# A change to a kernel

A Trainium2 kernel in raw Bass. Each change is traced through the code before it is run; then its result is given, and at the end why.

## The inputs

From the reference program:

~~~python
D_MODEL = 1024
BATCH = 1
SEQ = 256
DEPTH = 1
DEC_BATCH = 8
DEC_SEQ = 8
PAST_LEN = 2048
PAGE_SIZE = 128
D_MIX = D_MODEL
H_A = 4
DK_A = D_MIX // 2 // H_A
DV_A = D_MIX // 2 // H_A
H_B = 4
DV_B = D_MIX // 2 // H_B
DK_B = DV_B // 2
CONV_W = 4
CONV_CH = H_A * (2 * DK_A + DV_A)
CHUNK = 64
N_EXPERTS = 32
TOP_K = 4
D_FF = D_MODEL
SWIGLU_LIMIT = 7.0
SWIGLU_ALPHA = 1.702
MOE_BLOCK = 128
PLE_DIM = 256
EPS = 1e-6
NEG = -1e30
SPLITS = (CONV_CH, H_A * DV_A, H_A, H_A,
          H_B * DK_B, H_B * DK_B, H_B * DV_B, H_B * DV_B, H_B, H_B)
IN_W = sum(SPLITS)
kernel_name = "hymba_gdn_mlstm_moe_ple_step"
~~~

The reference program's inputs, by name, type and shape:

~~~text
x_prompt: float32 [1, 256, 1024]
x_sample: float32 [8, 8, 1024]
p_prompt: float32 [1, 1, 256, 256]
p_sample: float32 [1, 8, 8, 256]
state_conv: float32 [1, 8, 3, 1536]
state_gdn: float32 [1, 8, 4, 128, 128]
state_mlstm_c: float32 [1, 8, 4, 64, 128]
state_mlstm_n: float32 [1, 8, 4, 64]
state_mlstm_m: float32 [1, 8, 4]
norm_attn_g: float32 [1, 1024]
w_in: float32 [1, 1024, 3600]
conv_w: float32 [1, 4, 1536]
gdn_a_log: float32 [1, 4]
gdn_dt_bias: float32 [1, 4]
gdn_norm_g: float32 [1, 128]
mlstm_i_bias: float32 [1, 4]
mlstm_f_bias: float32 [1, 4]
mlstm_norm_g: float32 [1, 512]
w_out: float32 [1, 1024, 1024]
norm_moe_g: float32 [1, 1024]
router_w: float32 [1, 1024, 32]
router_b: float32 [1, 32]
expert_w_gu: float32 [1, 32, 1024, 2048]
expert_b_gu: float32 [1, 32, 2048]
expert_w_down: float32 [1, 32, 1024, 1024]
expert_b_down: float32 [1, 32, 1024]
norm_ple_g: float32 [1, 1024]
ple_gate_w: float32 [1, 1024, 1024]
ple_w: float32 [1, 256, 1024]
final_norm_g: float32 [1024]
~~~

## The kernel

This version passes the check below. Parts that the changes do not touch are left out, as marked.

~~~python
from contextlib import ExitStack
import concourse.bass as bass
from concourse import mybir
F32 = mybir.dt.float32
I32 = mybir.dt.int32
F32R = mybir.dt.float32r
ALU = mybir.AluOpType
ACT = mybir.ActivationFunctionType
AX = mybir.AxisListType.X
P = 128
D = 1024
KD = D // P
FF = 1024
H = 4
# ... lines 15 to 22 left out
ROWS = [128, 128, 64]
# ... lines 24 to 43 left out
def bc(ap, axis, n):
    v = ap.unsqueeze(axis)
    shape = list(v.shape)
    shape[axis] = n
    return v.to_broadcast(shape)
def build(nc, a, o):
    with ExitStack() as ctx:
# ... lines 51 to 53 left out
        def sem(name):
            if name not in sems:
                sems[name] = ctx.enter_context(nc.semaphore(name))
            return sems[name]
# ... lines 58 to 62 left out
        S = Sf[:, :].rearrange("p (s h v) -> p s h v", s=NSEQ, h=H)
# ... lines 64 to 66 left out
        ident = sb("ident", [P, P])
        ones = sb("ones", [P, P])
        upto = sb("upto", [P, P])
        upto_s = sb("upto_s", [64, 64])
        before = sb("before", [P, P])
# ... lines 72 to 93 left out
        igc = sb("igc", [P, 3, H])
        gcb = sb("gcb", [P, 3, 8])
# ... lines 96 to 122 left out
        MPREV, MCUM, MT, MNEW, DEN, RDEN, EINT, EMT, WL, FT = range(10)
        PB = [ctx.enter_context(nc.psum_tensor(f"bank{i}", [P, 512], F32)) for i in range(8)]
# ... lines 125 to 136 left out
        va = [take(H * (DK + 1)).rearrange("p (h v) -> p h v", h=H) for t in range(2)]
        assert at <= 4 * SLOTW
        at = 4 * SLOTW
        xcf = take(NCH * XC)
        xc = xcf.rearrange("p (c t) -> p c t", c=NCH)
        szo = take(8 * NTOK).rearrange("p (c t) -> p c t", c=8)
        lvl = take(7 * P).rearrange("p (l x) -> p l x", l=7)
        va.append(take(H * (DK + 1)).rearrange("p (h v) -> p h v", h=H))
        assert at <= NGU * SLOTW
        wbuf = [ring[:, (8 + 2 * i) * SLOTW:(10 + 2 * i) * SLOTW].rearrange("p (k n) -> p k n", k=KD) for i in range(2)]
        wo = ring[:, 8 * SLOTW:12 * SLOTW].rearrange("p (k n) -> p k n", k=KD)
        wple = ring[:, 8 * SLOTW:12 * SLOTW].rearrange("p (k n) -> p k n", k=KD)
        fgain = ring[:, 4 * SLOTW:4 * SLOTW + D]
        srow = ring[:, 10 * SLOTW:11 * SLOTW]
        xs = XS[:, :, :].rearrange("p t d -> p (t d)")
        vexp = [xs[0:64, 512 * i:512 * i + 512].rearrange("p (s v) -> p s v", s=4) for i in range(H)]
        crow = xcf[0:27, 0:NCH * P]
        scf = SC[:, :, :].rearrange("p b x -> p (b x)")
        vexp_m = [scf[0:64, 512 * i:512 * i + 512].rearrange("p (s v) -> p s v", s=4) for i in range(H)]
        def buf(i):
            return SC[:, i, :].rearrange("p (h x) -> p h x", h=H)
# ... lines 158 to 164 stand in the diff
        B_Y = [buf(6), xbuf[3], half(1, 0)]
        B_QK = [buf(7), buf(9), half(0, 1)]
        B_VB = [buf(8), buf(11), buf(13)]
        B_KBG = [None, buf(12), xbuf[4]]
        B_KD = [buf(10), buf(14), xbuf[5]]
        B_WT = [None, xbuf[0], None]
        strips = xcf[:, 0:3 * H * 280].rearrange("p (g c) -> p g c", c=280)
        def strip_rows(g):
            return strips[:, g:g + H, 24:280].rearrange("p h (s c) -> p h s c", c=32)[:, :, :, 0:LS]
        def strip(g, i):
            return strips[:, g, 24 + 32 * i - LS * (i % 4):56 + 32 * i - LS * (i % 4)]
# ... lines 176 to 185 stand in the diff
            return ap.rearrange("p h x -> p (h x)")
        B_TC = [paired(B_T[t])[:, 0:256].rearrange("p (h x) -> p h x", h=H) for t in range(2)]
        B_WC = [paired(B_T[t])[:, 256:512].rearrange("p (h x) -> p h x", h=H) for t in range(2)]
        B_YC = [paired(B_Y[t])[:, 0:256].rearrange("p (h x) -> p h x", h=H) for t in range(2)]
        HALF = [slice(0, 64), slice(64, 128)]
        identc = lvl[:, 6, 0:64]
        def proj_bank(j):
            return 4 + j % 4 if j < NCH else 6 + j % 2 if j < 19 else (2 if j % 2 else 6) if j < LATE else 0 if j == LATE else 2
        e_at = 0
        def etake(n):
            nonlocal e_at
            e_at += n
            assert e_at <= 15 * 512
            return scf[:, e_at - n:e_at]
        SEL = etake(3 * SL).rearrange("p (t s) -> p t s", t=3)
        SELG = etake(3 * P).rearrange("p (t h s) -> p t h s", t=3, h=2)
        SELT = etake(3 * P)
        xrow = etake(512)
        xg = etake(512).rearrange("p (j h s) -> p j h s", j=4, h=2)
        hS = etake(FF)
# ... lines 206 to 252 left out
        C_BANK = [4, 0, 3]
# ... lines 254 to 264 left out
        LAST_ORDER = (2, 0, 1)
        Y_ORDER = (0, 2, 1)
        Y_BANKS = [(5, 6), (3, 4), (2, 7)]
        ROUTED = {"larg": 1, "member": 2, "gates": 3, "half": 4, "tables": 5}
        TURNED = {"pT_ps": 1, "pos_ps": 2, "half_ps": 3, "half_xg": 4, "gT_ps": 5}
        TAKEN = {"pT": 1, "lexp": 2, "half": 3, "gT": 4}
        block = ctx.enter_context(nc.Block())
        @block.sync
        def _(sp):
# ... lines 274 to 277 left out
            for g, (_, c0) in enumerate(GROUPS):
# ... lines 279 to 287 left out
                if g == 0:
                    sp.dma_start(w16[:, :, 0:8], w_in[:, :, C_AB:C_AB + 8]).then_inc(sem("small_in"), 16)
                    sp.dma_start(w16[:, :, 8:16], w_in[:, :, C_IF:C_IF + 8]).then_inc(sem("small_in"), 16)
                    for i, name in enumerate(["gdn_a_log", "gdn_dt_bias", "mlstm_i_bias", "mlstm_f_bias"]):
                        sp.dma_start(bc16[:, 4 * i:4 * i + 4], a[name].to_broadcast([P, 4])).then_inc(sem("small_in"), 16)
                if g == 1:
# ... lines 294 to 296 left out
                    for s in range(NSEQ):
                        sp.dma_start(ms[LS * s:LS * s + LS, 2, MPREV, :], a["state_mlstm_m"][0, s:s + 1, :].to_broadcast([LS, H]))\
# ... lines 299 to 306 left out
                    sp.dma_start(rbias[:, :], a["router_b"].to_broadcast([P, NE])).then_inc(sem("moe_in"), 16)
# ... lines 308 to 322 left out
            sp.dma_start(o["m_p"][0], ms[0:1, 1, MNEW, :]).then_inc(sem("out"), 16)
# ... lines 324 to 344 left out
            sp.dma_start(o["m_s"][0], ms[0:LS * NSEQ:LS, 2, MNEW, :]).then_inc(sem("out"), 16)
# ... lines 346 to 374 left out
            sp.dma_start(fgain, a["final_norm_g"].rearrange("(o d) -> o d", o=1).to_broadcast([P, D])).then_inc(sem("fgain_in"), 16)
# ... lines 376 to 386 left out
        def _(pool):
            n = [0]
            def link(ins):
                n[0] += 1
                ins.then_inc(sem("pool_chain"), 1)
                pool.wait_ge(sem("pool_chain"), n[0])
# ... lines 393 to 397 left out
            fill(ident[:], 0.0)
            keep(ident[:], [[-1, P]], 0, 1, 1.0, ALU.not_equal)
            fill(nst[:], 1.0)
            nc.gpsimd.memset(ones[:], 1.0).then_inc(sem("consts"), 1)
# ... lines 402 to 410 left out
            fill(gcb[:], 0.0)
# ... lines 412 to 415 left out
            def rsqrt(ready, count, done, out, in_):
# ... lines 417 to 419 left out
                nc.gpsimd.tensor_tensor(out, in_, e.to_broadcast(sh), ALU.pow).then_inc(sem(done), 1)
# ... lines 421 to 459 left out
            link(nc.gpsimd.tensor_tensor(identc, ident[:, 0:64], ident[:, 64:128], ALU.add))
# ... lines 461 to 488 left out
        def _(pe):
            mm = nc.tensor.matmul
            turn = nc.tensor.transpose
            def bank(b, R, h, w):
                return PB[b][0:R, h * P:h * P + w]
            pe.wait_ge(sem("consts"), CONSTS["consts0"])
            def turn_state_rows():
                pe.wait_ge(sem("rows_in"), 16 * 2)
                for c in range(NCH):
                    turn(PB[1][:, 24 * c:24 * c + 24], srow[0:24, c * P:c * P + P], ident[0:24, 0:24])
            def turn_bias_rows():
                for c in range(16):
                    last = turn(PB[2][:, NE * c:NE * c + NE], srow[32:64, spread(c, 4)], ident[32:64, 32:64])
                last.then_inc(sem("rows_used"), 1)
            def turn_x(t):
                R = ROWS[t]
                pe.wait_ge(sem("xs"), t + 1)
                for hb in range(2):
# ... lines 507 to 509 left out
                    for k in range(4):
                        c = 4 * hb + k
                        last = turn(PB[4 + i % 2][:, k * P:k * P + R], XS[0:R, t, c * P:c * P + P], ident[0:R, 0:R])
                    last.then_inc(sem("xsT"), 1)
            def turn_rows_x(t, banks, added=None):
                R = ROWS[t]
                for hb in range(2):
                    if added is not None:
                        pe.wait_ge(sem("x1"), added + hb)
                    for k in range(4):
                        c = 4 * hb + k
                        last = turn(PB[banks[hb]][:, k * P:k * P + R], X[0:R, t, c * P:c * P + P], ident[0:R, 0:R])
# ... lines 522 to 524 left out
            turn(PB[0][:, 0:77], prow[:, :], ident[0:77, 0:77]).then_inc(sem("pcolT"), 1)
# ... lines 526 to 565 left out
            def norm_pair(p):
                if p == 0:
                    pe.wait_ge(sem("rows_out"), 2)
                for i in (2 * p, 2 * p + 1):
# ... lines 570 to 572 left out
                    mm(PB[1 + i % 2][:, 0:NTOK], ones[:], SC[:, 4 + i % 2, 0:NTOK], start=True, stop=True).then_inc(sem("nrm"), 1)
# ... lines 574 to 582 left out
            pe.wait_ge(sem("consts"), CONSTS["consts2"])
            for t in range(3):
                R = ROWS[t]
                mm(PB[0][0:R, 8 * t:8 * t + 8], upto[:] if t < 2 else upto_s[:], gl8[0:R, t, :], start=True, stop=True)
                mm(PB[0][0:R, 32 + 8 * t:40 + 8 * t], ones[:] if t < 2 else seg_s[:], gl8[0:R, t, :], start=True, stop=True)
            mm(PB[0][:, 64:128], ones[0:64, :], glx[:].rearrange("p s g -> p (s g)"), start=True, stop=True)\
                .then_inc(sem("cum"), 1)
            fill(2 * KD)
            norm_pair(0)
            fill(2 * KD)
            norm_pair(1)
            fill(2 * KD)
            norm_pair(2)
            fill(2 * KD)
            norm_pair(3)
            fill(2 * KD)
            pe.wait_ge(sem("cnew"), 1)
            pe.wait_ge(sem("proj_out"), NCH)
            for c in range(NCH):
                turn(bank(3 + c // 4, 27, c % 4, P), SC[:, 14, 27 * c:27 * c + 27], ident[:]).then_inc(sem("cnewT"), 1)
            fill(KD)
# ... lines 604 to 611 stand in the diff
                for h in range(H):
                    last = mm(bank(2, R, h, R), qkv[:, 4 + h, tk], qkv[:, h, tk], start=True, stop=True)
                last.then_inc(sem("kqv_ps"), 1)
                for h in range(H):
                    last = turn(bank(3, R, h, P), qkv[:, 4 + h, tk], ident[:])
                last.then_inc(sem("kqv_ps"), 1)
                for h in range(H):
                    last = turn(bank(4, R, h, P), qkv[:, 8 + h, tk], ident[:])
                last.then_inc(sem("kqv_ps"), 1)
            def turn_decay(t):
                R = ROWS[t]
                pe.wait_ge(sem("P1"), t + 1)
                for h in range(H):
                    last = turn(bank(5, R, h, R), B_P1[t][0:R, h, 0:R], ident[0:R, 0:R])
                last.then_inc(sem("A_ps"), 1)
            def halves(b, c0, lhs, rhs):
                for h in range(H):
                    for p in HALF:
                        last = mm(PB[b][p, c0 + 64 * h:c0 + 64 * h + 64], lhs(h, p), rhs(h, p), start=True, stop=True, skip_group_check=True)
                return last
            def invert_y(t, l, b):
# ... lines 633 to 635 left out
                                  start=True, stop=True, skip_group_check=True)
                elif l == 0:
                    last = halves(b, 0, lambda h, p: B_A[t][p, h, p], lambda h, p: ident[p, p])
                else:
                    last = halves(b, 0, lambda h, p: B_A[t][p, h, p], lambda h, p: B_WC[t][p, h, :])
                last.then_inc(sem("Y_ps"), 1)
            def invert_tw(t, l, b):
                if l == LH + 1:
                    for h in range(H):
                        last = mm(PB[b][0:64, 64 * h:64 * h + 64], B_TC[t][0:64, h, :], B_YC[t][0:64, h, :],
                                  start=True, stop=True, skip_group_check=True)
                elif l == 0:
                    last = halves(b, 0, lambda h, p: B_YC[t][p, h, :], lambda h, p: ident[p, p])
                else:
                    halves(b, 0, lambda h, p: B_YC[t][p, h, :], lambda h, p: B_TC[t][p, h, :])
                    last = halves(b, 256, lambda h, p: B_TC[t][p, h, :], lambda h, p: B_YC[t][p, h, :])
                last.then_inc(sem("TW_ps"), 1)
            def sample_step(n):
                tk = slice(256, 320)
                def out(j, h):
                    return PB[7][0:64, 256 * j + 64 * h:256 * j + 64 * h + 64]
# ... lines 657 to 664 stand in the diff
                    for h in range(H):
                        turn(out(0, h), B_P1[2][0:64, h, :], ident[0:64, 0:64])
                    for h in range(H):
                        last = mm(out(1, h), qkv[:, 4 + h, tk], qkv[:, h, tk], start=True, stop=True)
                elif n in (3, 4):
                    for h in range(H):
                        last = turn(bank(7, 64, h, P), qkv[:, (4 if n == 3 else 8) + h, tk], ident[:])
                else:
                    l, second = divmod(n - 5, 2)
                    for h in range(H):
                        Tl = ident[0:64, 0:64] if l == 0 else B_T[2][0:64, h, :]
                        if not second:
                            last = mm(out(0, h), B_A[2][0:64, h, :], ident[0:64, 0:64] if l == 0 else B_W[2][0:64, h, :],
                                      start=True, stop=True)
                        else:
                            if l < 2:
                                last = mm(out(0, h), B_Y[2][0:64, h, :], Tl, start=True, stop=True)
                            if l > 0:
                                last = mm(out(1, h), Tl, B_Y[2][0:64, h, :], start=True, stop=True)
                last.then_inc(sem("inv2_ps"), 1)
            pe.wait_ge(sem("cum_out"), 1)
# ... lines 686 to 733 left out
            def gdn_u(t):
# ... lines 735 to 740 left out
                if t > 0:
                    for h in range(H):
                        last = mm(bank(2, P, h, R), B_KBG[t][0:R, h, :], B_W[t][0:R, h, 0:R], start=True, stop=True)
                    last.then_inc(sem("wT_ps"), 1)
            def gdn_state_prompt():
                pe.wait_ge(sem("wT"), 1)
                pe.wait_ge(sem("Sp_done"), 1)
                for h in range(H):
                    mm(bank(1, P, h, P), B_WT[1][:, h, :], Sp[:, h, :], start=False, stop=True, skip_group_check=True)
                for h in range(H):
                    last = mm(bank(3, P, h, P), qkv[:, h, P:2 * P], Sp[:, h, :], start=True, stop=True)
# ... lines 752 to 765 left out
            def gdn_o(t):
                R = ROWS[t]
                pe.wait_ge(sem("vnew"), t + 1)
                for h in range(H):
                    last = mm(bank(2, R, h, P), B_QK[t][0:R, h, 0:R], B_VN[t][0:R, h, :], start=True, stop=True)
                last.then_inc(sem("o_ps"), 1)
                if t < 2:
                    if t == 1:
                        pe.wait_ge(sem("old_q"), 1)
                    for h in range(H):
                        last = mm(bank(3, P, h, P), B_KD[t][0:R, h, :], B_VN[t][0:R, h, :], start=True, stop=True)
                    last.then_inc(sem("dS_ps"), 1)
            def gdn_state_update(h):
                pe.wait_ge(sem("vx"), h + 1)
                if h == 1:
                    pe.wait_ge(sem("nums"), 3)
                if h > 1:
                    pe.wait_ge(sem("Ss_done"), h - 1)
                for n in range(2):
                    last = mm(PB[S_BANKS[h][n]][:, :], B_KD[2][32 * n:32 * n + 32, h, :], vexp[h][32 * n:32 * n + 32, :, :],
                              start=True, stop=True)
                last.then_inc(sem("dS_ps"), 1)
            def gdn_turn(t):
                R = ROWS[t]
                pe.wait_ge(sem("on"), t + 1)
                for h in range(H):
                    last = turn(bank(1 if t < 2 else 3, P, h, R), B_ON[t][0:R, h, :], ident[0:R, 0:R])
# ... lines 793 to 800 stand in the diff
                for q in range(2):
                    last = turn(bank(6, R, q, P), kp[:, q, tk], ident[:])
                last.then_inc(sem("kb_ps"), 1)
            def m_old_state_sample():
                pe.wait_ge(sem("C_in"), 32)
                pe.wait_ge(sem("strips"), 2)
                pe.wait_ge(sem("wT"), 2)
                for q in range(2):
                    for j in range(4):
                        for hh in range(2):
                            for g in range(2):
                                i = 4 * g + j
                                last = mm(PB[1][64 * hh + 32 * g:64 * hh + 32 * g + 32, 129 * q:129 * q + 129],
                                          strip(2 * H + 2 * q + hh, i), Cs[:, i, q, :], start=(j == 0), stop=(j == 3),
                                          skip_group_check=True)
                last.then_inc(sem("qC_ps"), 1)
            def m_last_max(t):
                pe.wait_ge(sem("mt"), t + 1)
                mm(PB[7][0:ROWS[t], 0:H], lastr[:] if t < 2 else lastr_s[:], ms[0:ROWS[t], t, MT, :], start=True, stop=True)\
                    .then_inc(sem("mnew_ps"), 1)
            def m_turn_scores(t):
                R = ROWS[t]
                pe.wait_ge(sem("s"), t + 1)
                for h in range(H):
                    last = turn(bank(5, R, h, R), M_S[0:R, h, 0:R], ident[0:R, 0:R])
                last.then_inc(sem("sT_ps"), 1)
            def m_num(t):
# ... lines 828 to 830 left out
                for h in range(H):
                    last = mm(PB[4 + 3 * (h // 2)][0:R, 129 * (h % 2):129 * (h % 2) + 129], M_ST[0:R, h, 0:R], va[t][0:R, h, :],
                              start=True, stop=True)
                last.then_inc(sem("num_ps"), 1)
            def m_old_state(t):
                pe.wait_ge(sem("kw"), t + 1)
# ... lines 837 to 841 left out
            def m_update(t):
                pe.wait_ge(sem("nums"), t + 1)
                for q in range(2):
                    for hh in range(2):
                        last = mm(PB[4][:, 129 * q:129 * q + 129], M_KW[:, 2 * q + hh, :], va[t][:, 2 * q + hh, :],
                                  start=(hh == 0), stop=(hh == 1))
                last.then_inc(sem("dC_ps"), 1)
            def m_forget_sample():
                pe.wait_ge(sem("fx"), 1)
                mm(PB[6][:, 0:NSEQ * H], ones[0:64, :], fx[:].rearrange("p s h -> p (s h)"), start=True, stop=True)\
                    .then_inc(sem("ft_ps"), 1)
            def m_update_sample(q, hh):
                pe.wait_ge(sem("vx"), H + q + 1)
                pe.wait_ge(sem("Ss_done"), 3 + q)
                for n in range(2):
                    last = mm(PB[CS_BANKS[q][n]][:, :], M_KW[32 * n:32 * n + 32, 2 * q + hh, :], vexp_m[2 * q + hh][32 * n:32 * n + 32, :, :],
# ... lines 858 to 860 left out
            def m_sums_sample():
                for i in range(4):
                    last = mm(PB[3][:, NTOK + NSEQ * (i // 2):NTOK + NSEQ * (i // 2) + NSEQ], M_KW[0:64, i, :], inds[:, :],
                              start=(i % 2 == 0), stop=(i % 2 == 1), skip_group_check=True)
                last.then_inc(sem("dC_ps"), 1)
            def m_turn(t):
                R = ROWS[t]
                pe.wait_ge(sem("hn"), t + 1)
                for h in range(H):
                    last = turn(bank(7, P, h, R), M_ON[t][0:R, h, :], ident[0:R, 0:R])
# ... lines 871 to 932 left out
            for t in range(3):
                R = ROWS[t]
                for k in range(2):
                    last = turn(PB[PT_BANKS[k]][:, OFF[t]:OFF[t] + R], ptk[0:R, t, P * k:P * k + P], ident[0:R, 0:R])
# ... lines 937 to 977 left out
            mm(PB[6][:, POS + NE:POS + 4 * NE], ones[:, :], bc(mem[:, 0, :], 1, 3), start=True, stop=False, skip_group_check=True)
            mm(PB[6][:, POS:POS + NE], before[:, :], mem[:, 0, :], start=False, stop=True, skip_group_check=True)
            mm(PB[6][:, POS + NE:POS + 2 * NE], before[:, :], mem[:, 1, :], start=False, stop=True, skip_group_check=True)
            mm(PB[6][:, POS + 2 * NE:POS + 4 * NE], ones[:, :], bc(mem[:, 1, :], 1, 2), start=False, stop=False, skip_group_check=True)
            mm(PB[6][:, POS + 2 * NE:POS + 3 * NE], before[0:64, :], mem[0:64, 2, :], start=False, stop=True, skip_group_check=True)
            mm(PB[6][:, POS + 3 * NE:POS + 4 * NE], ones[0:64, :], mem[0:64, 2, :], start=False, stop=True, skip_group_check=True)\
# ... lines 984 to 995 left out
            def turn_rows(b):
                pe.wait_ge(sem("xrow"), b + 1)
                for j in range(4):
                    last = turn(PB[7][:, P * j:P * j + P], xrow[:, spread(j, 2)], ident[:, :])
                last.then_inc(sem("xg_ps"), 1)
            def turn_select(b, bank):
                pe.wait_ge(sem("selg"), b + 1)
                for t in range(3):
                    last = turn(PB[bank][:, P * t:P * t + P], SELG[:, t, :, :].rearrange("p h s -> p (h s)"), ident[:, :])
# ... lines 1005 to 1011 left out
            def turn_half(i):
                if i:
                    pe.wait_ge(sem("xrow"), 1)
                else:
                    pe.wait_ge(sem("taken"), TAKEN["half"])
                for j in (2 * i, 2 * i + 1):
                    last = turn(PB[2 if i else 7][:, P * j:P * j + P], xrow[:, spread(j, 2)], ident[:, :])
# ... lines 1019 to 1073 left out
            def turn_hidden(b):
# ... lines 1075 to 1077 left out
                for m in range(KD):
                    last = turn(PB[2 + m // 4][:, P * (m % 4):P * (m % 4) + P], hS[:, spread(m, 4)], ident[:, :])
# ... lines 1080 to 1084 left out
            def turn_gates():
                pe.wait_ge(sem("gate4"), 1)
                turn(PB[2][0:2 * NSEQ, NTOK:NTOK + P], nrow[:, :, :].rearrange("p s q -> p (s q)"), ident[:])
                for t in range(3):
                    last = turn(PB[2][:, OFF[t]:OFF[t] + ROWS[t]], gate4[0:ROWS[t], t, :, :].rearrange("p g e -> p (g e)"), ident[0:ROWS[t], 0:ROWS[t]])
# ... lines 1090 to 1114 left out
            pe.wait_ge(sem("routed"), ROUTED["half"])
# ... lines 1116 to 1208 left out
        def _(act):
            A = nc.scalar.activation
            n = [0]
            def link(ins):
                n[0] += 1
                ins.then_inc(sem("act_chain"), 1)
                act.wait_ge(sem("act_chain"), n[0])
# ... lines 1216 to 1225 left out
            link(A(XS[:, 0, 0:1], ones[:, 0:1], ACT.Square))
# ... lines 1227 to 1242 left out
            A(z8[:].rearrange("p t g -> p (t g)"), z8[:].rearrange("p t g -> p (t g)"), ACT.Ln, bias=ones[:, 0:1])\
# ... lines 1244 to 1293 left out
            def decay(t):
                R = ROWS[t]
                act.wait_ge(sem("edarg"), t + 1)
                A(B_ED[t][0:R, :, 0:R], B_ED[t][0:R, :, 0:R], ACT.Exp).then_inc(sem("ed"), 1)
            for j in range(LATE):
                if j == 18:
                    act.wait_ge(sem("rows_stored"), 32)
                if 18 <= j <= 21:
                    ins = A(strips[:, 3 * (j - 18):3 * (j - 17), :].rearrange("p g c -> p (g c)"), ones[:, 0:1].to_broadcast([P, 3 * 280]),
# ... lines 1303 to 1331 left out
            def ps(b, R, w):
                return PB[b][0:R, :].rearrange("p (h x) -> p h x", h=H)[:, :, 0:w]
            def take_weights(t):
                act.wait_ge(sem("wT_ps"), t)
                if t == 1:
                    A(B_WT[1][:, :, :], ps(2, P, P), ACT.Copy, scale=-1.0).then_inc(sem("wT"), 1)
                else:
                    A(strip_rows(H), ps(2, P, 64).rearrange("p h (s i) -> p h s i", i=LS), ACT.Copy, scale=-1.0).then_inc(sem("wT"), 1)
            def take_values(t):
# ... lines 1341 to 1345 left out
                src = ps(1, R, P) if t < 2 else PB[3][64:128, :].rearrange("p (h x) -> p h x", h=H)
                A(B_VN[t][0:R, :, :], src, ACT.Copy).then_inc(sem("vnew"), 1)
            def take_scores(t):
                R = ROWS[t]
                act.wait_ge(sem("sT_ps"), t + 1)
                A(M_ST[0:R, :, 0:R], ps(5, R, R), ACT.Copy).then_inc(sem("sT"), 1)
            def decay_scores(t):
# ... lines 1353 to 1355 left out
                A(M_P[0:R, :, 0:R], M_P[0:R, :, 0:R], ACT.Exp).then_inc(sem("pexp"), 1)
# ... lines 1357 to 1363 left out
            A(Sp, ps(3, P, P), ACT.Copy).then_inc(sem("Sp_done"), 1)
# ... lines 1365 to 1421 left out
            def take_select(b, bank):
                act.wait_ge(sem("selT_ps"), b + 1)
                A(SELT, PB[bank][:, 0:3 * P], ACT.Copy).then_inc(sem("selT"), 1)
# ... lines 1425 to 1491 left out
        def _(dve):
            V = nc.vector
            n = [0]
            def link(ins):
                n[0] += 1
                ins.then_inc(sem("dve_chain"), 1)
                dve.wait_ge(sem("dve_chain"), n[0])
            def tell(ins, name, by=1):
                ins.then_inc(sem(name), by)
# ... lines 1501 to 1522 left out
            tell(V.tensor_reduce(stack[:, :], ident[:, :].rearrange("p (g e) -> p e g", g=4), AX, ALU.add), "g16_part")
# ... lines 1524 to 1537 left out
            V.tensor_tensor(igc[:, :, :], g16[:, :, 8:12], bc(bc16[:, 8:12], 1, 3), ALU.add)
# ... lines 1539 to 1558 left out
            for i in range(12):
                if i == 2:
                    dve.wait_ge(sem("cum"), 1)
                    for dst, c in ((gcb, 0), (gto, 32)):
# ... lines 1563 to 1565 left out
                    V.tensor_copy(ex[:, :, 0:4], gcb[:, :, 0:4])
                    V.tensor_tensor(ex[:, :, 4:8], gto[:, :, 0:4], gcb[:, :, 0:4], ALU.subtract)
                    V.tensor_tensor(igc[:, :, :], igc[:, :, :], gcb[:, :, 4:8], ALU.subtract)
                    tell(V.tensor_copy(ex[:, :, 8:12], gto[:, :, 0:4]), "exarg")
                if i in (7, 9, 11):
                    unit_length((i - 7) // 2)
                ch = (4 + i) if i < 4 else (i - 4 if i < 8 else i)
                dve.wait_ge(sem("proj_out"), i + 1)
                if i >= 2:
                    dve.wait_ge(sem("silu"), i - 1)
                acc = scf[:, 512 * (i % 2):512 * (i % 2) + L]
                for w in range(CW):
                    tap = pcol[:, 24 + 12 * w + ch:25 + 12 * w + ch]
                    if w == 0:
                        ins = V.tensor_scalar(acc, xc[:, ch, 0:L], tap, None, ALU.mult)
                    else:
                        ins = V.scalar_tensor_tensor(acc, xc[:, ch, w:w + L], tap, acc, ALU.mult, ALU.add)
                    if w < CW - 1:
                        link(ins)
                tell(ins, "conv")
            new = SC[:, 14, 0:27 * NCH].rearrange("p (c r) -> p c r", c=NCH)
            V.tensor_copy(new[:, :, 0:3], xc[:, :, TP:TP + 3])
            tell(V.tensor_copy(new[:, :, 3:27].rearrange("p c (s w) -> p c s w", w=3),
                               xc[:, :, XCW:XC].rearrange("p c (s x) -> p c s x", s=NSEQ)[:, :, :, LS:XCS]), "cnew")
            unit_length(3)
            dve.wait_ge(sem("expx"), 2)
# ... lines 1592 to 1606 stand in the diff
                link(V.tensor_tensor(B_ED[t][0:R, :, 0:R], Rps, bc(gcb[0:R, t, 0:4], 2, R), ALU.subtract))
                tell(V.tensor_tensor(B_ED[t][0:R, :, 0:R], B_ED[t][0:R, :, 0:R], bc(nU, 1, H), ALU.add), "edarg")
                dve.wait_ge(sem("kqv_ps"), 4 * t + 3)
                if t > 0:
                    V.tensor_tensor(B_KBG[t][0:R, :, :], ps(3, P), bc(kco[0:R, t, :], 2, P), ALU.mult)
                V.tensor_tensor(B_KD[t][0:R, :, :], ps(3, P), bc(ex[0:R, t, 4:8], 2, P), ALU.mult)
                dve.wait_ge(sem("kqv_ps"), 4 * t + 4)
                V.tensor_tensor(B_VB[t][0:R, :, :], ps(4, P), bc(beta[0:R, t, :], 2, P), ALU.mult)
                dve.wait_ge(sem("ed"), t + 1)
                dve.wait_ge(sem("kqv_ps"), 4 * t + 1)
                link(V.tensor_tensor(B_P1[t][0:R, :, 0:R], ps(1, R), B_ED[t][0:R, :, 0:R], ALU.mult))
# ... lines 1618 to 1625 stand in the diff
                return PB[b][p, 256 * j:256 * j + 256].rearrange("p (h x) -> p h x", h=H)
            def invert_y(t, l, n, b):
                dve.wait_ge(sem("Y_ps"), n)
                if l == LH + 1:
                    tell(V.tensor_copy(B_YC[t][0:64, :, :], half_bank(b, 0, HALF[0])), "Y")
                else:
                    tell(V.tensor_tensor(B_YC[t], half_bank(b, 0), bc(lvl[:, l, 0:64], 1, H), ALU.mult), "Y")
            def invert_tw(t, l, n, b):
                if l == 0:
                    dve.wait_ge(sem("Y"), n)
                    V.tensor_tensor(B_WC[t], bc(identc, 1, H), B_YC[t], ALU.subtract)
                dve.wait_ge(sem("TW_ps"), n)
                if l == LH + 1:
                    tell(V.tensor_scalar(B_W[t][0:64, :, 64:128], half_bank(b, 0, HALF[0]), -1.0, None, ALU.mult), "TW")
                    return
                ins = V.tensor_tensor(B_TC[t], bc(identc, 1, H) if l == 0 else B_TC[t], half_bank(b, 0), ALU.subtract)
                if l == LH:
                    for p in HALF:
                        ins = V.tensor_tensor(B_W[t][p, :, p], B_WC[t][p, :, :], half_bank(b, 1, p), ALU.subtract)
                elif l > 0:
                    ins = V.tensor_tensor(B_WC[t], B_WC[t], half_bank(b, 1), ALU.subtract)
                tell(ins, "TW")
            def sample_step(step):
# ... lines 1649 to 1651 left out
                if step == 1:
                    link(V.tensor_tensor(B_ED[2][0:64, :, :], z[0], bc(gcb[0:64, 2, 0:4], 2, 64), ALU.subtract))
                    tell(V.tensor_tensor(B_ED[2][0:64, :, :], B_ED[2][0:64, :, :], bc(negU_s[:], 1, H), ALU.add), "edarg")
                    dve.wait_ge(sem("ed"), 3)
                    link(V.tensor_tensor(B_P1[2][0:64, :, :], z[1], B_ED[2][0:64, :, :], ALU.mult))
                    ins = V.tensor_tensor(B_P1[2][0:64, :, :], B_P1[2][0:64, :, :], bc(before[0:64, 0:64], 1, H), ALU.mult)
                elif step == 2:
                    V.tensor_tensor(B_QK[2][0:64, :, :], z[1], B_ED[2][0:64, :, :], ALU.mult)
                    ins = V.tensor_tensor(B_A[2][0:64, :, :], z[0], bc(beta[0:64, 2, :], 2, 64), ALU.mult)
                elif step == 3:
                    V.tensor_tensor(B_KBG[2][0:64, :, :], wide, bc(kco[0:64, 2, :], 2, P), ALU.mult)
                    ins = V.tensor_tensor(B_KD[2][0:64, :, :], wide, bc(ex[0:64, 2, 4:8], 2, P), ALU.mult)
                elif step == 4:
                    ins = V.tensor_tensor(B_VB[2][0:64, :, :], wide, bc(beta[0:64, 2, :], 2, P), ALU.mult)
                else:
                    l, second = divmod(step - 5, 2)
                    if not second:
                        ins = V.tensor_tensor(B_Y[2][0:64, :, :], z[0], bc(lvl[0:64, l, 0:64], 1, H), ALU.mult)
                    else:
                        old = [bc(ident[0:64, 0:64], 1, H)] * 2 if l == 0 else [B_T[2][0:64, :, :], B_W[2][0:64, :, :]]
                        if l < 2:
                            V.tensor_tensor(B_T[2][0:64, :, :], old[0], z[0], ALU.subtract)
                        ins = V.tensor_tensor(B_W[2][0:64, :, :], old[1], B_Y[2][0:64, :, :] if l == 0 else z[1], ALU.subtract)
# ... lines 1675 to 1681 stand in the diff
                if l < 5:
                    sample_step(2 * l + 1)
                for t in range(2):
                    invert_tw(t, l, 2 * l + t + 1, 3 * t + 1)
                if l < 5:
                    sample_step(2 * l + 2)
            def ps(b, R, w):
                return PB[b][0:R, :].rearrange("p (h x) -> p h x", h=H)[:, :, 0:w]
            def mv(t, i):
                return ms[0:ROWS[t], t, i, :]
            def moments(t, i, src):
                R = ROWS[t]
                link(V.tensor_tensor(SQ[0:R, :, :], src, src, ALU.mult))
                link(V.tensor_reduce(st[0:R, t, i, :], SQ[0:R, :, :], AX, ALU.add))
                tell(V.tensor_scalar(st[0:R, t, i, :], st[0:R, t, i, :], 1.0 / DK, EPS, ALU.mult, ALU.add), "hms")
            def normed(t, i, src, out, name):
                R = ROWS[t]
                dve.wait_ge(sem("hrs"), 2 * t + i + 1)
                tell(V.tensor_tensor(out[0:R, :, :], src[0:R, :, :], bc(ms[0:R, t, 10 + i, :], 2, DK), ALU.mult), name)
            def mix(t, i, b):
                R = ROWS[t]
# ... lines 1703 to 1707 left out
                tell(V.tensor_tensor(xT[:, 4 * i:4 * i + 4, tk], ps(b, P, R), szo[:, 4 * i:4 * i + 4, tk], ALU.mult), "mix")
            def gdn_old(t):
                R = ROWS[t]
                dve.wait_ge(sem("wqS_ps"), t)
                link(V.tensor_tensor(B_O[t][0:R, :, :], ps(3, R, P), bc(ex[0:R, t, 0:4], 2, P), ALU.mult))
                V.nop().then_inc(sem("old_q"), 1)
            def gdn_out(t):
                R = ROWS[t]
                dve.wait_ge(sem("o_ps"), t + 1)
                if t == 0:
                    link(V.tensor_copy(B_O[t][0:R, :, :], ps(2, R, P)))
                else:
                    link(V.tensor_tensor(B_O[t][0:R, :, :], B_O[t][0:R, :, :], ps(2, R, P), ALU.add))
            def gdn_state(t):
                dve.wait_ge(sem("Sp_done"), 1)
                link(V.tensor_tensor(Sp, Sp, bc(ex[:, 1, 8:12], 2, DK), ALU.mult))
                dve.wait_ge(sem("dS_ps"), 2)
                tell(V.tensor_tensor(Sp, Sp, ps(3, P, P), ALU.add), "Sp_done")
            def gdn_spread(h):
                tell(V.tensor_tensor(vexp[h][:, :, :], bc(B_VN[2][0:64, h, :], 1, 4), bc(inds4[:, :], 2, DK), ALU.mult), "vx")
            def gdn_add(h):
                dve.wait_ge(sem("decayed"), h + 1)
# ... lines 1730 to 1740 stand in the diff
                R = ROWS[t]
                nL = negL[:] if t < 2 else negL_s[:]
                dve.wait_ge(sem("C_ps"), t + 1)
                Cps = PB[C_BANK[t]][0:R, 0:4 * R].rearrange("p (h x) -> p h x", h=H)
                link(V.tensor_tensor(M_P[0:R, :, 0:R], Cps, bc(nL, 1, H), ALU.add))
                link(V.tensor_reduce(mv(t, MCUM), M_P[0:R, :, 0:R], AX, ALU.max))
                link(V.tensor_tensor(mv(t, MCUM), mv(t, MCUM), mv(t, MPREV), ALU.max))
                tell(V.tensor_tensor(mv(t, MT), gcb[0:R, t, 4:8], mv(t, MCUM), ALU.add), "mt")
                V.tensor_tensor(M_P[0:R, :, 0:R], M_P[0:R, :, 0:R], bc(mv(t, MCUM), 2, R), ALU.subtract)
                link(V.tensor_tensor(mv(t, EINT), mv(t, MPREV), mv(t, MCUM), ALU.subtract))
                dve.wait_ge(sem("mt"), t + 1)
                tell(V.tensor_scalar(mv(t, EMT), mv(t, MT), -1.0, None, ALU.mult), "marg")
            def m_scores(t):
                R = ROWS[t]
                dve.wait_ge(sem("pexp"), t + 1)
                dve.wait_ge(sem("qkb_ps"), t + 1)
                tell(V.tensor_tensor(M_S[0:R, :, 0:R], ps(5, R, R), M_P[0:R, :, 0:R], ALU.mult), "s")
            def m_weights(t):
                R = ROWS[t]
                dve.wait_ge(sem("mnew_ps"), t + 1)
                tell(V.tensor_copy(mv(t, MNEW), PB[7][0:R, 0:H]), "mnew")
                dve.wait_ge(sem("mnew"), t + 1)
                V.tensor_tensor(mv(t, WL), igc[0:R, t, :], mv(t, MNEW), ALU.subtract)
                link(V.tensor_tensor(mv(t, FT), mv(t, MPREV), mv(t, MNEW), ALU.subtract))
                tell(V.tensor_tensor(ms[0:R, t, WL:FT + 1, :], ms[0:R, t, WL:FT + 1, :], bc(gto[0:R, t, 4:8], 1, 2), ALU.add), "warg")
            def m_keys(t):
                R = ROWS[t]
                if t == 0:
                    link(V.memset(M_KW[:, :, :], 0.0))
                dve.wait_ge(sem("wexp"), t + 1)
                dve.wait_ge(sem("kb_ps"), t + 1)
                for hh in range(2):
                    ins = V.tensor_tensor(M_KW[0:R, hh::2, 64 * hh:64 * hh + 64],
                                          PB[6][0:R, 0:256].rearrange("p (q x) -> p q x", q=2)[:, :, 64 * hh:64 * hh + 64],
                                          bc(ms[0:R, t, WL, hh::2], 2, DQ), ALU.mult)
                tell(ins, "kw")
            def m_out(t):
# ... lines 1778 to 1800 left out
                link(V.scalar_tensor_tensor(mv(t, DEN), M_NUM[0:R, :, DK], -1.0, M_NUM[0:R, :, DK], ALU.mult, ALU.max))
                link(V.tensor_tensor(mv(t, DEN), mv(t, DEN), mv(t, EMT), ALU.max))
                link(V.reciprocal(mv(t, RDEN), mv(t, DEN)))
                link(V.tensor_tensor(M_N[0:R, :, :], M_NUM[0:R, :, 0:DK], bc(mv(t, RDEN), 2, DK), ALU.mult))
                moments(t, 1, M_N[0:R, :, :])
            def m_state(t):
                src = PB[4][:, 0:258].rearrange("p (q v) -> p q v", q=2)
                V.tensor_copy(ftp[0:64, 0, :], ms[0:64, 1, FT, 0::2])
                link(V.tensor_copy(ftp[64:128, 0, :], ms[64:128, 1, FT, 1::2]))
                dve.wait_ge(sem("Cp_done"), 1)
                link(V.tensor_tensor(Cp, Cp, bc(ftp[:, 0, :], 2, DK + 1), ALU.mult))
                dve.wait_ge(sem("dC_ps"), 2)
                tell(V.tensor_tensor(Cp, Cp, src, ALU.add), "Cp_done")
            def m_spread(q):
                for hh in range(2):
                    ins = V.tensor_tensor(vexp_m[2 * q + hh][:, :, :], bc(va[2][0:64, 2 * q + hh, 0:DK], 1, 4), bc(inds4[:, :], 2, DK), ALU.mult)
                tell(ins, "vx")
            def m_add(q):
                dve.wait_ge(sem("decayed"), H + q + 1)
                dve.wait_ge(sem("dC_ps"), 3 + q)
                for n in range(2):
                    ins = V.tensor_tensor(Cs[:, 4 * n:4 * n + 4, q, 0:DK], Cs[:, 4 * n:4 * n + 4, q, 0:DK],
                                          PB[CS_BANKS[q][n]][:, :].rearrange("p (s v) -> p s v", s=4), ALU.add)
                tell(ins, "Cs_done")
            def m_add_sums():
                dve.wait_ge(sem("decayed"), H + 2)
# ... lines 1827 to 1833 stand in the diff
            moments(0, 0, B_O[0][:, :, :])
# ... lines 1835 to 1841 stand in the diff
            normed(0, 1, M_N, M_ON[0], "hn")
            m_max(1)
            mix(0, 1, 7)
            gdn_old(1)
            m_scores(1)
            gdn_out(1)
            moments(1, 0, B_O[1][:, :, :])
            m_weights(1)
# ... lines 1850 to 1856 stand in the diff
            m_state(1)
            normed(1, 1, M_N, M_ON[1], "hn")
            m_max(2)
            mix(1, 1, 7)
            m_scores(2)
            m_weights(2)
            m_keys(2)
            tell(V.tensor_tensor(fx[:, :, :], bc(ms[0:64, 2, FT, :], 1, NSEQ), bc(lasts[:, :], 2, H), ALU.mult), "fx")
            gdn_old(2)
            gdn_out(2)
            moments(2, 0, B_O[2][0:64, :, :])
            gdn_spread(0)
            add_attention(0, 1)
            normed(2, 0, B_O[2], B_ON[2], "on")
            m_out(2)
            dve.wait_ge(sem("ft_ps"), 1)
            for hh in range(2):
                ins = V.tensor_copy(ftp[64 * hh:64 * hh + 64, :, :],
                                    PB[6][64 * hh:64 * hh + 64, 0:NSEQ * H].rearrange("p (s h) -> p s h", h=H)[:, :, hh::2])
            tell(ins, "fx")
            mix(2, 0, 3)
# ... lines 1878 to 1896 left out
            for m2 in range(2):
                dst = X[0:64, 2, 512 * m2:512 * m2 + 512]
                tell(V.tensor_tensor(dst, dst, PB[7][64 * m2:64 * m2 + 64, :], ALU.add), "x1")
# ... lines 1900 to 1921 left out
            for t in range(3):
                ins = V.tensor_tensor_scan(INC[:, t, :], ones[:, 0:NE], EQ[:, t, :], 0.0, ALU.mult, ALU.add)
# ... lines 1924 to 1976 left out
            def hidden(b, out):
                e = b if type(b) is int else dve.value_load(etab[0:1, bass.ds(b, 1)], min_val=0, max_val=NE - 1)
                def biased(dst, h, c0):
                    for i in range(2):
                        ins = V.tensor_tensor(dst[:, 4 * i:4 * i + 4, :],
                                              PB[2 + i][:, :].rearrange("p (k h s) -> p k h s", k=4, h=2)[:, :, h, :],
                                              bgu[:, c0 + 4 * i:c0 + 4 * i + 4, bass.ds(e, 1)].to_broadcast([P, 4, SL]), ALU.add)
# ... lines 1984 to 2027 left out
            link(V.tensor_tensor_scan(cum, ones[:, 0:NE], nov, 0.0, ALU.mult, ALU.add))
# ... lines 2029 to 2086 left out
            for i in range(6):
                t, m2 = LAST_ORDER[i // 2], i % 2
                R = ROWS[t]
                dve.wait_ge(sem("gate"), i + 1)
                dve.wait_ge(sem("pw"), 2 * t + m2 + 1)
                link(V.tensor_tensor(gsc[i % 2][0:R, :], gsc[i % 2][0:R, :], pw[t][0:R, 512 * m2:512 * m2 + 512], ALU.mult))
                dst = X[0:R, t, 512 * m2:512 * m2 + 512]
# ... lines 2094 to 2103 left out
            for m2 in range(2):
                cols = slice(512 * m2, 512 * m2 + 512)
# ... lines 2106 to 2130 left out
~~~

## The check

Each version is built for the chip and then run in the instruction-level simulator with its race detector on. The run must end, and the outputs must be finite and agree with the reference within bounds. A version can fail by a data race, a semaphore race, a deadlock, NaN or inf, wrong values, a read of memory that it has not written, or a refusal by the build. The simulator fills memory that was never written with NaN and refuses most reads of bytes that still belong to an earlier tile.

## Change 1, to the kernel above

~~~diff
--- before.py
+++ after.py
@@ -158,7 +158,7 @@
         xbuf = [xs[:, 512 * i:512 * i + 512].rearrange("p (h x) -> p h x", h=H) for i in range(6)]
         def half(i, j):
             return SC[:, i, 256 * j:256 * j + 256].rearrange("p (h x) -> p h x", h=H)
-        B_DG, B_ED, B_P1, SQ = [buf(0), buf(15), half(2, 0)], [buf(1), buf(1), half(1, 0)], [buf(2), buf(2), half(2, 1)], buf(1)
+        B_ED, B_P1, SQ = [buf(1), buf(1), half(1, 0)], [buf(2), buf(2), half(2, 1)], buf(1)
         B_A = [buf(3), xbuf[0], half(2, 0)]
         B_T = [buf(4), xbuf[1], half(2, 1)]
         B_W = [buf(5), xbuf[2], half(0, 0)]
@@ -176,10 +176,9 @@
         B_VN = [xbuf[3], xbuf[3], buf(2)]
         B_O = [xbuf[1], xbuf[1], buf(11)]
         B_ON = [buf(2), buf(2), buf(9)]
-        M_DG, M_P, M_S, M_ST, M_KW = buf(15), buf(4), buf(6), buf(3), buf(5)
+        M_P, M_S, M_ST, M_KW = buf(4), buf(6), buf(3), buf(5)
         M_NUM = scf[:, 7 * 512:7 * 512 + H * 129].rearrange("p (h v) -> p h v", h=H)
         M_N, M_ON = buf(10), [xbuf[2], xbuf[2], buf(6)]
-        DIAG = {"gdn0": 1, "gdn1": 2, "gdn2": 3, "m0": 4, "m1": 5, "m2": 6}
         NLV = [7, 7, 3]
         LH = 5
         def paired(ap):
@@ -604,8 +603,11 @@
             def prepare(t):
                 R, o0 = ROWS[t], OFF[t]
                 tk = slice(o0, o0 + R)
-                pe.wait_ge(sem("diag"), DIAG[f"gdn{t}"])
-                mm(PB[0][0:R, 0:4 * R], ones[0:R, 0:R], B_DG[t][0:R, :, 0:R], start=True, stop=True).then_inc(sem("R_ps"), 1)
+                if t > 0:
+                    pe.wait_ge(sem("edarg"), t)
+                for h in range(H):
+                    last = turn(bank(0, R, h, R), gcb[0:R, t, h:h + 1].to_broadcast([R, R]), ident[0:R, 0:R])
+                last.then_inc(sem("R_ps"), 1)
                 for h in range(H):
                     last = mm(bank(1, R, h, R), qkv[:, 4 + h, tk], qkv[:, 4 + h, tk], start=True, stop=True)
                 last.then_inc(sem("kqv_ps"), 1)
@@ -657,8 +659,8 @@
                 if n > 1:
                     pe.wait_ge(sem("inv2"), n - 1)
                 if n == 1:
-                    pe.wait_ge(sem("diag"), DIAG["gdn2"])
-                    mm(PB[7][0:64, 0:256], ones[0:64, 0:64], B_DG[2][0:64, :, :], start=True, stop=True)
+                    for h in range(H):
+                        turn(out(0, h), gcb[0:64, 2, h:h + 1].to_broadcast([64, 64]), ident[0:64, 0:64])
                     for h in range(H):
                         last = mm(out(1, h), qkv[:, 4 + h, tk], qkv[:, 4 + h, tk], start=True, stop=True)
                 elif n == 2:
@@ -793,8 +795,11 @@
                 last.then_inc(sem("mixT_ps"), 1)
             def m_scores(t):
                 R, tk = ROWS[t], slice(OFF[t], OFF[t] + ROWS[t])
-                pe.wait_ge(sem("diag"), DIAG[f"m{t}"])
-                mm(PB[C_BANK[t]][0:R, 0:4 * R], ones[0:R, 0:R], M_DG[0:R, :, 0:R], start=True, stop=True).then_inc(sem("C_ps"), 1)
+                for h in range(H):
+                    last = turn(PB[C_BANK[t]][0:R, R * h:R * h + R], igc[0:R, t, h:h + 1].to_broadcast([R, R]), ident[0:R, 0:R])
+                last.then_inc(sem("C_ps"), 1)
+                if t > 0:
+                    pe.wait_ge(sem("kw"), t)
                 for h in range(H):
                     last = mm(bank(5, R, h, R), qm[:, h, tk], kp[:, h // 2, tk], start=True, stop=True)
                 last.then_inc(sem("qkb_ps"), 1)
@@ -1592,15 +1597,11 @@
             link(V.tensor_tensor(kco[:, :, :], beta[:, :, :], ex[:, :, 0:4], ALU.mult))
             V.nop().then_inc(sem("cum_out"), 1)
             dve.wait_ge(sem("qkn"), 8)
-            def decay_diag(t):
-                tell(V.tensor_tensor(B_DG[t][:, :, :], bc(ident[:, :], 1, H), bc(gcb[:, t, 0:4], 2, P), ALU.mult), "diag")
             def prepare(t):
                 R = ROWS[t]
                 nU = negU[:] if t < 2 else negU_s[:]
                 def ps(b, w):
                     return PB[b][0:R, :].rearrange("p (h x) -> p h x", h=H)[:, :, 0:w]
-                if t == 0:
-                    decay_diag(0)
                 V.memset(B_W[t][64:128, :, 0:64], 0.0)
                 dve.wait_ge(sem("R_ps"), t + 1)
                 Rps = PB[0][0:R, 0:4 * R].rearrange("p (h x) -> p h x", h=H)
@@ -1618,8 +1619,6 @@
                 tell(V.tensor_tensor(B_P1[t][0:R, :, 0:R], B_P1[t][0:R, :, 0:R], bc(before[0:R, 0:R], 1, H), ALU.mult), "P1")
                 dve.wait_ge(sem("kqv_ps"), 4 * t + 2)
                 V.tensor_tensor(B_QK[t][0:R, :, 0:R], ps(2, R), B_ED[t][0:R, :, 0:R], ALU.mult)
-                if t == 0:
-                    decay_diag(1)
                 dve.wait_ge(sem("A_ps"), t + 1)
                 tell(V.tensor_tensor(B_A[t][0:R, :, 0:R], ps(5, R), bc(beta[0:R, t, :], 2, R), ALU.mult), "A")
             def half_bank(b, j, p=slice(0, P)):
@@ -1675,7 +1674,6 @@
                 tell(ins, "inv2")
             prepare(0)
             prepare(1)
-            tell(V.tensor_tensor(B_DG[2][0:64, :, :], bc(ident[0:64, 0:64], 1, H), bc(gcb[0:64, 2, 0:4], 2, 64), ALU.mult), "diag")
             for l in range(7):
                 for t in range(2):
                     invert_y(t, l, 2 * l + t + 1, 3 * t)
@@ -1730,11 +1728,9 @@
                 dve.wait_ge(sem("dS_ps"), 2 + h + 1)
                 V.tensor_tensor(S[:, 0:4, h, :], S[:, 0:4, h, :], ps(S_BANKS[h][0], P, P), ALU.add)
                 tell(V.tensor_tensor(S[:, 4:8, h, :], S[:, 4:8, h, :], ps(S_BANKS[h][1], P, P), ALU.add), "Ss_done")
-            def m_diag(t):
-                R = ROWS[t]
-                tell(V.tensor_tensor(M_DG[0:R, :, 0:R], bc(ident[0:R, 0:R], 1, H), bc(igc[0:R, t, :], 2, R), ALU.mult), "diag")
+            def m_previous(t):
                 if t == 1:
-                    V.tensor_copy(mv(1, MPREV), mv(0, MNEW))
+                    link(V.tensor_copy(mv(1, MPREV), mv(0, MNEW)))
                 if t == 2:
                     dve.wait_ge(sem("S_in"), 16 + 16 * NSEQ)
             def m_max(t):
@@ -1827,7 +1823,6 @@
                 dve.wait_ge(sem("dC_ps"), 5)
                 tell(V.tensor_tensor(nrow[:, :, :], Cs[:, :, :, DK],
                                      PB[3][:, NTOK:NTOK + 2 * NSEQ].rearrange("p (q s) -> p s q", q=2), ALU.add), "Cs_done")
-            m_diag(0)
             m_max(0)
             gdn_out(0)
             m_scores(0)
@@ -1835,7 +1830,7 @@
             m_weights(0)
             m_keys(0)
             normed(0, 0, B_O[0], B_ON[0], "on")
-            m_diag(1)
+            m_previous(1)
             mix(0, 0, 1)
             m_out(0)
             dve.wait_ge(sem("wT_ps"), 1)
@@ -1850,7 +1845,7 @@
             gdn_state(1)
             m_keys(1)
             normed(1, 0, B_O[1], B_ON[1], "on")
-            m_diag(2)
+            m_previous(2)
             mix(1, 0, 1)
             m_out(1)
             add_attention(0, 0)
~~~

### Trace

1. The hunks, in order.
 - `B_DG`, `M_DG` and the `DIAG` table go. They used buf(0), buf(15) and half(2,0).
 - PE `prepare(t)`: the `diag` wait and the ones-by-diagonal matmul into bank 0 become `edarg >= t` for t > 0 and four transposes of a broadcast `gcb` column.
 - PE `sample_step(1)`: the same exchange, into bank 7 columns 0:256, with no wait of its own.
 - PE `m_scores(t)`: four transposes of `igc` into `C_BANK[t]` (4, 0, 3), then `kw >= t` for t > 0 before banks 5 and 6 are written.
 - DVE: `decay_diag`, the third gdn diagonal and `m_diag` go. `m_previous` keeps the MPREV copy, now linked, and the `S_in` wait. `m_diag(0)` has no successor.

2. Values. The old product gives out[i,j] = sum over k of diag(g)[k,j] = g[j]. The transpose input is in[p,x] = g[p], so out[x,p] = g[p]. The two agree. For `prepare`, R is 128, so `bank(0, R, h, R)` is columns 128h to 128h+127, and `Rps` reads 0:512 as four blocks of 128. In `sample_step`, `out(0, h)` is 64h, and z[0] is read as four blocks there. In `m_scores(2)`, `R * h` gives 0, 64, 128, 192 and `Cps` reads 0:256. All layouts match.

3. Is the operand legal? `gcb[0:R, t, h:h+1].to_broadcast([R, R])` is a PE read from SBUF with one row per partition and free step 0. The Trainium skill, on TensorE, puts the fast weight load's column step in a range from -1,023 to 1,024, which contains 0. The output is fp32 in PSUM, at most 128 columns per instruction and inside one bank. The allocation lines of `gcb` and `igc` name no dtype, as those of `ident` do not, so the types agree.

4. Do four transposes in one bank harm each other? The PSUM page says `first_mm` clears bits, not data, and nothing accumulates on these columns. In bank 7, `out(1, h)` follows with `start=True, stop=True` on columns 256 and up. The first blocks' data stays.

5. Who writes `gcb` and `igc` before the PE reads them? `fill(gcb[:], 0.0)` on Pool comes first, then the DVE copies at i == 2, and `igc` is reduced by `gcb[:, :, 4:8]` there as well. Later on the same in-order engine come the linked `kco` and `V.nop().then_inc(sem("cum_out"), 1)`. The PE has `pe.wait_ge(sem("cum_out"), 1)` after its helper definitions and before the unprinted calls. That wait closes the read for all three tiles. It also closes the reuse of bank 0 against the DVE copies out of the cumulative sums.

6. Bank 0 at t = 1. The old guard, diag 2, came after the DVE read of `Rps`. In the new code the DVE reads `Rps` in a linked `tensor_tensor` and only then issues the op that tells `edarg`. `edarg >= 1` therefore means the t = 0 read is complete. The value 1 cannot come from another tile, because the t = 1 increment needs `R_ps >= 2`, which the PE has not yet sent. Closed.

7. The removed diag 1 wait also implied `dve.wait_ge(sem("qkn"), 8)`, since `decay_diag(0)` comes after that wait on the DVE. Does the PE still know that q and k are normalised when it multiplies `qkv[:, 4 + h, tk]`? The PE lines after `cum_out` are left out, so no printed line gives or denies a wait on `qkn`. The separate `cum_out` wait would have been redundant if diag 1 alone had guarded the calls, so explicit waits there are plausible. This stays open.

8. Bank 7 at sample step 1. The old diag 3 followed `prepare(1)` on the DVE. The first inversion product of tile 1 consumes `B_A[1]`, whose `A` increment is the last op of `prepare(1)`. The DVE consumes `invert_y` for both tiles before `sample_step(1)`, which suggests the PE is past A = 2 by then. Earlier bank 7 readers (among them those of projections 13, 15, 17) lie in unprinted lines. Nothing printed shows a hazard.

9. `m_scores(0)` on bank 4. The DVE's last reader of the inversion in bank 4 is `invert_tw(1, 6, 14, 4)`; the old diag 4 followed it. The new code has no wait of its own before the turns. If the PE has already waited for `TW >= 14`, as the gdn_u weights of tile 1 require, it is closed. The place of the call is left out. This is a possible race, not an established one.

10. `m_scores(1)` on bank 0: its last printed DVE reader is `invert_y(0, ...)`, and the dependent TW product needs Y first. Tile 0's scores use bank 4, so they do not interfere. Bank 5 was last read by ACT through `sT`, which neither diag 5 nor `kw` covered; the numerator product reads `M_ST`. Bank 6 holds `kb`, read by `m_keys(0)`; the reader's own increment is `kw` 1, and the PE now waits for exactly that before it writes bank 6. Closed.

11. `m_scores(2)` on bank 3: `gdn_state(1)` reads dS there, and the old diag 6 came after it. The `kw >= 2` wait stands after the turns into bank 3, so it does not guard them. `gdn_turn(1)` waits `on >= 2` and `m_old_state(1)` waits `kw >= 2`; both increments follow `gdn_state(1)` on the DVE. Either call placed before `m_scores(2)` closes it, and the DVE order (`on` 2, mix, `m_out(1)`, then `m_max(2)`) points that way. The PE call order is unprinted.

12. Could a new wait deadlock? `edarg` 1 precedes the old diag 2 on the DVE; `kw` 1 precedes diag 5 and `kw` 2 precedes diag 6. Each new wait is met no later than the one it replaces. The new `link` in `m_previous(1)` waits only on its own copy. It orders MPREV before `m_max(1)`, and `mv(0, MNEW)` was already waited for by `mnew >= 1`.

13. Removed buffers: no printed line still names `B_DG`, `M_DG`, `DIAG` or `diag`. Nothing else moves into buf(0), buf(15) or half(2,0), so no new overlap in SBUF arises.

14. Weighing. Values, shapes, operands and the two added waits hold. The riskiest new access is the transpose into `C_BANK[t]`, bank 4 for tile 0 and bank 3 for tile 2, followed by the q/k reads of `prepare(0)`. The likely closing lines are the waits on `on` and `kw` in `gdn_turn` and `m_old_state`, and unprinted waits for tile 0. A pass is forecast, with a data race on PSUM or `qkv` as the main alternative.

Verdict before the run: it passes the check (chance of passing: 66 in 100).

### Result

The version failed with a data race.

~~~text
PsumBankConflict: PSUM bank conflict (core 0): PE WRITE(bank2) and the earlier DVE READ(bank2) both use PSUM bank 2, partitions 0-31, and nothing orders them: the earlier instruction is DVE instruction #110 and engine PE is only synchronized with DVE instructions through #109.
Prior Instruction I-3733 : DVE TensorTensor wait:S[kqv_ps]>=2 out=[dt.float32@SC_set+3584:[[8192, 128], [1, 512]]] in=[dt.float32@bank2_set:[[512, 128], [1, 512]], dt.float32@SC_set+512:[[8192, 128], [1, 512]]] op=AluOpType.mult 
Current Instruction I-836 :  PE Matmult out=[dt.float32@bank2_set:[[512, 128], [1, 128]]] in=[dt.float32@ring_set+128:[[24576, 128], [1, 128]], dt.float32@ring_set+1408:[[24576, 128], [1, 128]]] start_tensor_calc=True stop_tensor_calc=True tile_size=(128, 128) tile_position=(0, 0) 
~~~

## Trying a fix

`I-836` is `prepare(1)`'s first q/k product: its operands at 128 and 1408 are `qkv` channels 0 and 4 from token 128. The DVE read, #110, is `prepare(0)`'s `B_QK[0]` product (`SC` offset 3584). It follows the `P1` increment, through which (#109) the PE is synchronized. The removed `diag` 2 came after that read; its replacement, `edarg` 1, comes before it. The repair needs a DVE increment after the read: `A` 1, the next one, covers bank 0 too. The `A_ps` it needs comes from `turn_decay(0)`, evidently already issued. Other removed `diag` waits lost later DVE reads likewise. `TW` 14, `kw` before the `C_BANK` turns and `A` 2 restore printed order for banks 4, 0, 3 and 7; whether left-out waits already cover these is unknown.

~~~diff
--- before.py
+++ after.py
@@ -605,5 +605,5 @@
                 tk = slice(o0, o0 + R)
                 if t > 0:
-                    pe.wait_ge(sem("edarg"), t)
+                    pe.wait_ge(sem("A"), t)
                 for h in range(H):
                     last = turn(bank(0, R, h, R), gcb[0:R, t, h:h + 1].to_broadcast([R, R]), ident[0:R, 0:R])
@@ -660,4 +660,5 @@
                     pe.wait_ge(sem("inv2"), n - 1)
                 if n == 1:
+                    pe.wait_ge(sem("A"), 2)
                     for h in range(H):
                         turn(out(0, h), gcb[0:64, 2, h:h + 1].to_broadcast([64, 64]), ident[0:64, 0:64])
@@ -796,9 +797,11 @@
             def m_scores(t):
                 R, tk = ROWS[t], slice(OFF[t], OFF[t] + ROWS[t])
+                if t == 0:
+                    pe.wait_ge(sem("TW"), 14)
+                else:
+                    pe.wait_ge(sem("kw"), t)
                 for h in range(H):
                     last = turn(PB[C_BANK[t]][0:R, R * h:R * h + R], igc[0:R, t, h:h + 1].to_broadcast([R, R]), ident[0:R, 0:R])
                 last.then_inc(sem("C_ps"), 1)
-                if t > 0:
-                    pe.wait_ge(sem("kw"), t)
                 for h in range(H):
                     last = mm(bank(5, R, h, R), qm[:, h, tk], kp[:, h // 2, tk], start=True, stop=True)
~~~

`A` 1 follows the `B_QK[0]` read on the DVE, so bank 2 is free when `prepare(1)` writes it. `A` 2, `TW` 14 and each `kw` precede the `diag` increments once awaited at the same places, so those waits cannot add a deadlock. For `A` 1 the risk is the unprinted call order: `turn_decay(0)` must come before `prepare(1)`, which #109 supports. A later fault hidden by this one remains possible, but a pass is likelier. Chance of passing: 86 in 100.

The patched version passed the check.

The pass confirms that the `A` wait orders the reported pair; the patched version was not run on a chip. It gives more order than needed: the bank 0 turns needed only `edarg`, and `A` 1 also holds them behind the DVE reads of banks 2 and 5. No run shows that the other three waits are needed. For "restore printed order for banks 4, 0, 3 and 7": no earlier DVE read of bank 7 is printed.

## Why change 1 failed

The rule comes from the message and the code: where two engines use one PSUM bank and quadrant, something must order them, here the PE write after the earlier DVE read. An increment vouches only for what its in-order engine has done or waited for up to it. Before the change `decay_diag(1)` stood behind every bank read that `prepare(1)` relied on.

By the PSUM page, a TensorE write beside a VectorE read of one bank and quadrant raises `PSUM_COLLISION` and can spoil data. An overlap on a chip would do harm (not run).

The trace in hindsight. Step 6 is right about bank 0 but stopped early. It asked what `edarg >= 1` covers for bank 0 only, although the removed wait stood before every product of `prepare(1)`, banks 1 to 4. No step visited bank 2. Walking the DVE `prepare(0)` after `"edarg"` shows the reads of banks 3, 4 and 1 ahead of `"P1"`, and the bank 2 read after it, with no increment of its own.

Step 12 noted that each new wait is met no later than the old one, but used this only against deadlock; being met earlier is the danger. Step 14's claim that the added waits hold is therefore false for the `edarg` wait. Its choice of the transposes into `C_BANK[t]` as the riskiest access also missed the fault.

Step 3 leaned on the fast weight load range, which the Trainium skill limits to non-fp32 weights, so it proves nothing for an fp32 operand. For the possible races of steps 9 and 11 the patched version waits for `TW` 14 and, before the turns, for `kw` 2. Both follow the DVE reads that those steps name. Whether left-out waits already covered them stays unknown.

To carry over. When a semaphore wait is replaced by one on an earlier increment of the same in-order engine, list every access and every wait of that engine between the two increments, and check them against each PSUM bank and buffer that the waiting engine then uses, not only the bank of the replaced product.
